# A change to a kernel

A Trainium2 kernel in raw Bass. Each change is traced through the code before it is run; then its result is given, and at the end why.

## The inputs

From the reference program:

~~~python
D_MODEL = 1024
BATCH = 1
SEQ = 512
DEPTH = 1
DEC_BATCH = 8
DEC_SEQ = 8
PAST_LEN = 4096
PAGE_SIZE = 128
PLE_DIM = 256
MIX_WIDTH = D_MODEL
MLSTM_WIDTH = MIX_WIDTH // 2
MLSTM_HEADS = 4
MLSTM_DH = MLSTM_WIDTH // MLSTM_HEADS
MLSTM_CHUNK = 64
POOL_WIDTH = MIX_WIDTH - MLSTM_WIDTH
POOL_WINDOWS = (2, 4, 8, 16)
POOL_GROUPS = len(POOL_WINDOWS)
POOL_GDIM = POOL_WIDTH // POOL_GROUPS
POOL_BUF = max(POOL_WINDOWS) - 1
IN_COLS = 4 * MLSTM_WIDTH + 2 * MLSTM_HEADS + POOL_WIDTH
N_EXPERTS = 64
TOP_K = 8
N_EXPERT_GROUPS = 8
TOPK_GROUPS = 4
EXPERT_FF = 256
SHARED_FF = 256
ROUTED_SCALE = 2.5
MOE_BLOCK = 1024
NORM_EPS = 1e-6
kernel_name = "hymba_mlstm_pool_moe_ple_step"
~~~

The reference program's inputs, by name, type and shape:

~~~text
x_prompt: float32 [1, 512, 1024]
x_sample: float32 [8, 8, 1024]
p_prompt: float32 [1, 1, 512, 256]
p_sample: float32 [1, 8, 8, 256]
state_C: float32 [1, 8, 4, 128, 128]
state_n: float32 [1, 8, 4, 128]
state_m: float32 [1, 8, 4]
state_pool: float32 [1, 8, 15, 512]
norm_mix_g: float32 [1, 1024]
w_in: float32 [1, 1024, 2568]
b_igate: float32 [1, 4]
b_fgate: float32 [1, 4]
head_norm_g: float32 [1, 512]
w_pool: float32 [1, 4, 128, 128]
pool_scale: float32 [1, 512]
w_out: float32 [1, 1024, 1024]
norm_ffn_g: float32 [1, 1024]
router_w: float32 [1, 1024, 64]
router_bias: float32 [1, 64]
ex_w1: float32 [1, 64, 1024, 256]
ex_w3: float32 [1, 64, 1024, 256]
ex_w2: float32 [1, 64, 256, 1024]
sh_w1: float32 [1, 1024, 256]
sh_w3: float32 [1, 1024, 256]
sh_w2: float32 [1, 256, 1024]
norm_ple_g: float32 [1, 1024]
w_ple_gate: float32 [1, 1024, 1024]
w_ple_proj: float32 [1, 256, 1024]
final_norm_g: float32 [1024]
~~~

## The kernel

This version passes the check below. Parts that the changes do not touch are left out, as marked.

~~~python
from contextlib import ExitStack
import concourse.bass as bass
# ... lines 3 to 15 stand in the diff
    g = []
    for i in range(NT):
        g += [(("x1T", i, 0), "v"), (("x1T", i, 1), "s")]
    g += [(("g", 0), "v"), (("g", 1), "v")]
    g += [(("q", j, n), "s") for j in range(H) for n in range(2)]
# ... lines 21 to 44 left out
    g += wo(0) + wo(1) + norm2(0) + wo(2) + shared(0) + norm2(1) + wo(3) + shared(1) + norm2(2)
    g += wo(4) + shared(2) + norm2(3)
    g += [(("pT", i), "s") for i in range(NT)]
    g += shared(3) + norm2(4)
    g += [(("pj", i, n), "s") for i in range(2) for n in range(2)]
# ... lines 50 to 57 stand in the diff
                 norm_ffn_g, router_w, router_bias, ex_w1, ex_w3, ex_w2, sh_w1, sh_w3, sh_w2,
                 norm_ple_g, w_ple_gate, w_ple_proj, final_norm_g,
                 y_prompt, y_sample, C_prompt, n_prompt, m_prompt, pool_prompt,
                 C_sample, n_sample, m_sample, pool_sample):
    _, SEQ, DM = x_prompt.shape
    NB, DS, _ = x_sample.shape
    H = state_C.shape[2]
    NE = ex_w1.shape[1]
    FF = ex_w1.shape[3]
    PLE = p_prompt.shape[3]
    R = state_pool.shape[2]
    NP_ = SEQ // P
    NT = NP_ + 1
    NS = NB * DS
    T = SEQ + NS
    TH = T // 2
    KT = DM // P
    MW = H * P
    DE = P + 1
    ROWS = [P] * NP_ + [NS]
# ... lines 78 to 81 left out
    K = 8
    PASSES = -(-T // P)
    NEX = NE + 2
    assert (SEQ, NS, DM, H, NE, FF, PLE, R) == (512, 64, 1024, 4, 64, 256, 256, 15)
# ... lines 86 to 90 left out
    with ctx:
        def sb(name, shape, dt=F32):
            return ctx.enter_context(nc.sbuf_tensor(name, shape, dt))
        def sem(name):
            return ctx.enter_context(nc.semaphore(name))
# ... lines 96 to 102 stand in the diff
        mixT = mixpj[:, 0:KT * T].rearrange("p (c t) -> p c t", t=T)
        proj = mixpj[:, :].rearrange("p (i n) -> p i n", n=DM)
        ring = sb("ring", [P, 2, KT * 512])
        g_a = sb("g_a", [P, DM])
        g_b = sb("g_b", [P, DM])
        ident = sb("ident", [P, P])
        tri = sb("tri", [P, P])
        before = sb("before", [P, P])
        onesf = sb("onesf", [P, P])
        iotaf = sb("iotaf", [P, P])
        iotap = sb("iotap", [P, P])
        small = sb("small", [P, 32])
        eps_c, neg_half = small[:, 0:1], small[:, 1:2]
        gate_b = small[:, 2:3]
        hn_g = small[:, 4:8]
# ... lines 118 to 123 stand in the diff
        used = {"mixer": 0, "experts": 0}
        def carve(phase, n, at=None):
            if at is None:
                at = used[phase]
                used[phase] += n
                assert used[phase] <= ARENA
            return arena[:, at:at + n], at
        def mx(n):
            return carve("mixer", n)[0]
        def ex(n):
            return carve("experts", n)[0]
# ... lines 135 to 191 left out
        for _ in range(2):
            w13.append(ex(2 * KT * FF).rearrange("p (w c f) -> p w c f", w=2, f=FF))
            w2s.append(ex(2 * DM).rearrange("p (c n) -> p c n", n=DM))
        xg = [ex(DM) for _ in range(2)]
# ... lines 196 to 207 stand in the diff
        rbias = ex(NE)
        rw = arena[:, og_at:og_at + KT * NE].rearrange("p (c e) -> p c e", e=NE)
        p_at = og_at + KT * NE
        ptile = arena[:, p_at:p_at + NT * PLE].rearrange("p (i n) -> p i n", n=PLE)
# ... lines 212 to 227 stand in the diff
        bank = [ctx.enter_context(nc.psum_tensor(f"bank{k}", [P, 512], F32)) for k in range(8)]
        s_x = [sem(f"s_xin{i}") for i in range(NT)]
        s_small = sem("s_small")
        s_ga, s_gb = sem("s_ga"), sem("s_gb")
        s_ring = [sem("s_ring0"), sem("s_ring1")]
        s_wg = sem("s_wg")
        s_state = sem("s_state")
        s_c0 = sem("s_c0")
        s_const = sem("s_const")
        filled = sem("filled")
# ... lines 238 to 243 stand in the diff
        s_dif, s_exp, s_msk, s_pt = sem("s_dif"), sem("s_exp"), sem("s_msk"), sem("s_pt")
        s_difs, s_exps, s_msks, s_vb, s_place = (sem(n) for n in ("s_difs", "s_exps", "s_msks", "s_vb", "s_place"))
        s_sqh, s_var, s_pw, s_ha = sem("s_sqh"), sem("s_var"), sem("s_pw"), sem("s_ha")
        s_stat = sem("s_stat")
        s_sh, s_p, s_rt = sem("s_sh"), sem("s_p"), sem("s_rt")
        s_x1 = sem("s_x1")
        s_silu_sh, s_hsh = sem("s_silu_sh"), sem("s_hsh")
        s_xsd = [sem("s_xsd0"), sem("s_xsd1")]
        s_sel0 = sem("s_sel0")
        s_np = sem("s_np")
        s_carried = sem("s_carried")
        s_w13 = [sem("s_w13a"), sem("s_w13b")]
        s_w2 = [sem("s_w2a"), sem("s_w2b")]
        s_gather = [sem("s_gather0"), sem("s_gather1")]
        s_scatter = [sem("s_scatter0"), sem("s_scatter1")]
        (s_cols, s_onehot, s_index, s_h, s_xgT0, s_out1, s_silu, s_xgT1, s_hT, s_out0,
# ... lines 260 to 267 stand in the diff
        GROUPS = psum_groups(NT, H, KT)
        AT = {key: n for n, (key, _) in enumerate(GROUPS)}
        ORD, seen = {}, {"v": 0, "s": 0}
        for key, e in GROUPS:
            seen[e] += 1
            ORD[key] = (e, seen[e])
        def free_bank(pe, *key):
# ... lines 275 to 278 left out
            return bank[g % 8]
        def full_bank(eng, *key):
            eng.wait_ge(filled, AT[key] + 1)
            return bank[AT[key] % 8]
        def after(eng, *key):
            eng.wait_ge(filled, AT[key] + 1)
        def wait_drained(eng, *key):
            e, n = ORD[key]
            eng.wait_ge(drained[e], n)
        progress = {"v": 0, "s": 0}
        def drain(e, ins, *key):
            progress[e] += 1
            assert ORD[key] == (e, progress[e]), (key, ORD[key], progress[e])
            ins.then_inc(drained[e], 1)
# ... lines 293 to 306 left out
        def _(sp):
            xin = [x_prompt[0, P * i:P * i + P, :] for i in range(NP_)] + [x_sample.rearrange("b t d -> (b t) d")]
            sp.dma_start(x[:, 0, :], xin[0]).then_inc(s_x[0], 16)
            sp.dma_start(g_a[:, :], bc(norm_mix_g[0])).then_inc(s_ga, 16)
            for i in range(1, NT):
                sp.dma_start(x[0:ROWS[i], i, :], xin[i]).then_inc(s_x[i], 16)
            wi = w_in[0].rearrange("(p c) n -> p c n", c=KT)
            sp.wait_ge(s_const, 1)
# ... lines 315 to 347 left out
            sp.dma_start(g_b[:, :], bc(norm_ffn_g[0])).then_inc(s_gb, 16)
# ... lines 349 to 379 left out
            sp.dma_start(rw, router_w[0].rearrange("(p c) e -> p c e", c=KT)).then_inc(s_rt, 16)
            sp.dma_start(rbias, bc(router_bias[0])).then_inc(s_rt, 16)
            def load_expert(j, w1, w3, w2, s13, s2):
                sp.dma_start(w13[j][:, 0], w1.rearrange("(p c) f -> p c f", c=KT)).then_inc(s13, 16)
                sp.dma_start(w13[j][:, 1], w3.rearrange("(p c) f -> p c f", c=KT)).then_inc(s13, 16)
# ... lines 385 to 390 left out
            sp.wait_ge(s_xs, NT)
            sp.dma_start(g_a[:, :], bc(norm_ple_g[0])).then_inc(s_ga, 16)
            for i in range(NT):
                if i == NT - 1:
                    load_chunk("pj")
                sp.wait_ge(s_xs, NT + i + 1)
# ... lines 397 to 402 stand in the diff
            sp.wait_ge(s_np, 1)
            passes = sp.value_load(np_i[0:1, 0:1], min_val=1, max_val=PASSES)
            with sp.Fori(2, passes * NE, 2) as n:
                for j in range(2):
                    e = sp.snap((n + j) % NE)
                    sp.wait_ge(s_mm1, n + j - 1)
                    sp.dma_start(w13[j][:, 0], ex_w1[0, bass.ds(e, 1)].rearrange("a (p c) f -> p (a c) f", c=KT)
                                 ).then_inc(s_w13[j], 16)
                    sp.dma_start(w13[j][:, 1], ex_w3[0, bass.ds(e, 1)].rearrange("a (p c) f -> p (a c) f", c=KT)
                                 ).then_inc(s_w13[j], 16)
# ... lines 413 to 418 stand in the diff
                sp.dma_start(yout[i], og[i % 2][0:ROWS[i], :]).then_inc(s_yo[i % 2], 16)
            sp.wait_ge(s_yo[0], 16 * 3)
            sp.wait_ge(s_yo[1], 16 * 2)
        @block.gpsimd
        def _(pool):
            n_step = [0]
            def link(ins):
                n_step[0] += 1
                ins.then_inc(pool_step, 1)
                pool.wait_ge(pool_step, n_step[0])
            pool.memset(wg, 0.0).then_inc(s_const, 1)
            pool.memset(eps_c, EPS)
            pool.memset(neg_half, -0.5)
# ... lines 432 to 439 left out
            pool.affine_select(out=ident[:, :], in_=ident[:, :], compare_op=ALU.not_equal, fill=1.0, base=0,
                               pattern=[[-1, P]], channel_multiplier=1).then_inc(s_const, 1)
# ... lines 442 to 445 left out
            pool.affine_select(out=tri[:, :], in_=tri[:, :], compare_op=ALU.is_ge, fill=0.0, base=0,
                               pattern=[[1, P]], channel_multiplier=-1)
            pool.affine_select(out=before[:, :], in_=before[:, :], compare_op=ALU.is_ge, fill=0.0, base=-1,
                               pattern=[[1, P]], channel_multiplier=-1)
            pool.affine_select(out=sel4, in_=sel4, compare_op=ALU.not_equal, fill=1.0, base=0,
                               pattern=[[-1, H], [0, P]], channel_multiplier=1)
            link(pool.affine_select(out=bmask[:, 0:NB], in_=bmask[:, 0:NB], compare_op=ALU.is_ge, fill=0.0, base=0,
                                    pattern=[[-DS, NB]], channel_multiplier=1))
            pool.affine_select(out=bmask[:, 0:NB], in_=bmask[:, 0:NB], compare_op=ALU.is_ge, fill=0.0, base=DS - 1,
                               pattern=[[DS, NB]], channel_multiplier=-1)
            bd3 = bd.rearrange("p (b t) -> p b t", t=DS)
            pool.affine_select(out=bd3, in_=tri[0:NS, 0:NS].rearrange("p (b t) -> p b t", t=DS),
# ... lines 458 to 467 stand in the diff
                r = ROWS[i]
                pool.wait_ge(s_sq, count + i + 1)
# ... lines 470 to 475 stand in the diff
                if g == 0:
                    wait_drained(pool, "buf")
                else:
                    pool.wait_ge(s_pooled, g)
                src = uext[:, g, :]
                at = 0
                for k in range(g + 1):
# ... lines 483 to 485 left out
                    ins = pool.tensor_tensor(dst[:, at:EXT], src[:, at:EXT], src[:, at - w:EXT - w], ALU.add)
# ... lines 487 to 499 left out
            pool.tensor_tensor(Ds, Ds, bd.unsqueeze(1).to_broadcast([NS, H, NS]), ALU.mult).then_inc(s_msks, 1)
            for n, (r, i0, i1) in enumerate(((P, 0, NP_), (NS, NP_, NT))):
                pool.wait_ge(s_var, n + 1)
                nh = neg_half[0:r, :].unsqueeze(2).to_broadcast([r, i1 - i0, H])
                pool.tensor_tensor(fac[0:r, 3, i0:i1, :], fac[0:r, 2, i0:i1, :], nh, ALU.pow).then_inc(s_pw, 1)
            wait_drained(pool, "haT", NT - 1)
            pool.wait_ge(s_stat, 16 * STORES)
# ... lines 507 to 528 stand in the diff
                pool.wait_ge(s_index, base + n)
                wait_on_its_own()
                pool.indirect_dma_start(xg[b], None, xs_dram,
                                        bass.IndirectOffsetOnAxis(slot[k][:, 0:1], 0),
                                        bounds_check=T - 1, oob_is_err=False).then_inc(s_gather[b], 16)
            pool.wait_ge(s_np, 1)
            passes = pool.value_load(np_i[0:1, 0:1], min_val=1, max_val=PASSES)
            with pool.Fori(0, passes, 1) as r:
                gather(r * NEX, 1, 0, 0)
                gather(r * NEX, 2, 1, 1)
                with pool.Fori(0, NE, 4) as n:
                    for j in range(4):
                        pool.wait_ge(s_pxt, r * (NE + 1) + n + (j + 1))
# ... lines 542 to 569 stand in the diff
                r = ROWS[i]
                act.activation(junk[0:r, :], x[0:r, i, :], ACT.Square, accum_out=ss[0:r, i:i + 1]).then_inc(s_sq, 1)
                act.wait_ge(s_sq, n)
            for i in range(NT + 1):
                if i < NT:
                    act.wait_ge(s_x[i], 16)
                    square(i, i + 1)
                if i >= 1:
                    b = full_bank(act, "x1T", i - 1, 1)
                    r = ROWS[i - 1]
                    drain("s", act.copy(xT[:, 4:8, tok(i - 1)], b[:, :].rearrange("p (c t) -> p c t", t=P)[:, :, 0:r]),
# ... lines 581 to 585 left out
            for j in range(H):
                for n in range(2):
                    b = full_bank(act, "q", j, n)
                    drain("s", act.mul(qT[:, j, TH * n:TH * n + TH], b[:, 0:TH], float(P) ** -0.5), "q", j, n)
# ... lines 590 to 592 left out
            for j in range(H):
                for n in range(2):
                    b = full_bank(act, "k", j, n)
                    drain("s", act.copy(kT[:, j, TH * n:TH * n + TH], b[:, 0:TH]), "k", j, n)
            act.wait_ge(s_small, 16 * 5)
            for j in range(H):
                for n in range(2):
                    b = full_bank(act, "mix", j, n)
                    drain("s", act.activation(mixT[:, H + j, TH * n:TH * n + TH], b[:, 0:TH], ACT.Copy,
                                              scale=pl_s[:, j:j + 1]), "mix", j, n)
            b = full_bank(act, "pp")
            drain("s", act.copy(ppo, b[0:R, :]), "pp")
            b = full_bank(act, "ps")
            drain("s", act.copy(pso, b[0:NS, :]), "ps")
            for h in range(H):
# ... lines 608 to 612 left out
                drain("s", act.activation(so[:, h, :], b[:, :], ACT.Tanh, scale=0.5), "o", h)
                for i in range(NP_):
                    b = full_bank(act, "num", h, i)
                    drain("s", act.copy(nb[:, i, h, :], b[:, 0:DE]), "num", h, i)
# ... lines 617 to 624 left out
            for h in range(H):
                b = full_bank(act, "Cp", h)
                drain("s", act.copy(Cp[:, h, :], b[:, 0:DE]), "Cp", h)
            b = full_bank(act, "kns")
            drain("s", act.copy(kws, b[0:NS, :].rearrange("p (h d) -> p h d", d=P)), "kns")
            b = full_bank(act, "o", 4)
            drain("s", act.activation(so[0:NS, 4, :], b[0:NS, :], ACT.Tanh, scale=0.5), "o", 4)
            b = full_bank(act, "nT")
            drain("s", act.copy(numT, b[:, 0:H * NS].rearrange("p (h t) -> p h t", t=NS)), "nT")
            b = full_bank(act, "nTt")
            drain("s", act.copy(nb[0:NS, NP_, :, 0:P], b[0:NS, :].rearrange("p (h d) -> p h d", d=P)), "nTt")
            wait_drained(act, "nTt")
            for h in range(H):
                ins = act.activation(junk[0:NS, 0:P], nb[0:NS, NP_, h, 0:P], ACT.Square,
                                     accum_out=fac[0:NS, 0, NP_, h:h + 1])
# ... lines 640 to 643 left out
            drain("s", act.copy(nout[0:H, P:2 * P], b[0:H, P:2 * P]), "nout")
# ... lines 645 to 647 left out
            def x2t(i):
                r = ROWS[i]
                b = full_bank(act, "x2T", i, 1)
                drain("s", act.copy(xT[:, 4:8, tok(i)], b[:, :].rearrange("p (c t) -> p c t", t=P)[:, :, 0:r]),
                      "x2T", i, 1)
                b = full_bank(act, "r", i)
                drain("s", act.activation(sc_[0:r, i, :], b[0:r, 0:NE], ACT.Tanh, scale=0.5), "r", i)
# ... lines 655 to 658 left out
            def sht(i):
                r = ROWS[i]
                b = full_bank(act, "shT", i)
                drain("s", act.copy(hT[:, :, 0:r], b[:, 0:2 * P].rearrange("p (c t) -> p c t", t=P)[:, :, 0:r]),
# ... lines 663 to 677 left out
            for i in range(NT):
                b = full_bank(act, "pT", i)
                r = ROWS[i]
                drain("s", act.copy(pT[:, :, tok(i)], b[:, 0:2 * P].rearrange("p (c t) -> p c t", t=P)[:, :, 0:r]),
# ... lines 682 to 684 left out
            def pj(i):
                r = ROWS[i]
                for n in range(2):
                    b = full_bank(act, "pj", i, n)
                    drain("s", act.copy(proj[0:r, i, 512 * n:512 * n + 512], b[0:r, :]), "pj", i, n)
# ... lines 690 to 694 left out
            def xg_half(base, n, b):
                act.wait_ge(s_pxt, base + n)
                act.copy(xgT[b][:, 4:8, :], bank[1][:, :].rearrange("p (c t) -> p c t", t=P)).then_inc(s_xgT1, 1)
            act.wait_ge(s_np, 1)
            passes = act.value_load(np_i[0:1, 0:1], min_val=1, max_val=PASSES)
            with act.Fori(0, passes, 1) as r:
                xg_half(r * (NE + 1), 1, 0)
                with act.Fori(0, NE, 4) as n:
                    for j in range(4):
# ... lines 704 to 706 left out
                        act.activation(hs, bank[2][:, 0:FF], ACT.Silu).then_inc(s_silu, 1)
                        xg_half(r * (NE + 1) + n, j + 2, 1 - b)
                        act.wait_ge(s_pht, blk)
                        act.copy(hT, bank[4][:, 0:2 * P].rearrange("p (c t) -> p c t", t=P)).then_inc(s_hT, 1)
                        act.wait_ge(s_mm2, blk)
# ... lines 712 to 733 stand in the diff
            def link(ins):
                n_step[0] += 1
                ins.then_inc(dve_step, 1)
                dve.wait_ge(dve_step, n_step[0])
            def swizzled(row, r):
                return row[0:r, :].rearrange("t (c p) -> t p c", p=P)
            def normalise(i, dst, g, count):
                r = ROWS[i]
                dve.wait_ge(s_rstd, count + i + 1)
                dve.scalar_tensor_tensor(out=swizzled(dst, r), in0=x[0:r, i, :].rearrange("t (p c) -> t p c", c=KT),
                                         scalar=rstd[0:r, i:i + 1],
                                         in1=g[0:r, :].rearrange("t (p c) -> t p c", c=KT),
                                         op0=ALU.mult, op1=ALU.mult).then_inc(s_xs, 1)
            def turned(key, i):
                b = full_bank(dve, key, i, 0)
                r = ROWS[i]
                drain("v", dve.tensor_copy(xT[:, 0:4, tok(i)],
# ... lines 751 to 760 left out
            for n in range(2):
# ... lines 762 to 764 left out
                drain("v", dve.tensor_scalar(r_f[:, c], b[32:32 + H, 0:TH], gate_b[32:32 + H, :], None, ALU.add),
# ... lines 766 to 771 left out
            dve.wait_ge(s_const, 3)
# ... lines 773 to 788 left out
            dve.wait_ge(s_const, 3)
            for j in range(H):
                for n in range(2):
# ... lines 792 to 799 left out
                    drain("v", ins, "u", j, n)
# ... lines 801 to 804 left out
            drain("v", ins, "buf")
# ... lines 806 to 824 left out
            for i in range(NT):
                b = full_bank(dve, "v", i)
                r = ROWS[i]
                drain("v", dve.tensor_copy(v[0:r, i, :, 0:P], b[0:r, :].rearrange("p (h d) -> p h d", d=P)), "v", i)
# ... lines 829 to 833 left out
            drain("v", dve.tensor_copy(anat[0:NS, :, NP_, :], nat[0:NS, :, NP_, :]), "nat")
# ... lines 835 to 837 left out
            for h in range(H):
# ... lines 839 to 842 left out
                for j in range(NP_):
                    dve.tensor_scalar(D[:, BLK[j]:BLK[j + 1]], b[:, P * j:SEQ], anat[:, 0, j, h:h + 1], 0.0,
                                      ALU.subtract, ALU.max).then_inc(s_dif, 1)
                dve.wait_ge(s_dif, NP_ * h + NP_)
                drain("v", dve.memset(small[0:1, 30:31], 0.0), "Mb", h)
                if h:
                    after(dve, "num", h - 1, NP_ - 1)
                for j in range(NP_):
                    b = full_bank(dve, "S", h, j)
                    dve.wait_ge(s_msk, NP_ * h + j + 1)
                    drain("v", dve.tensor_tensor(PT[:, BLK[j]:BLK[j + 1]], b[:, 0:SEQ - P * j],
                                                 D[:, BLK[j]:BLK[j + 1]], ALU.mult), "S", h, j)
                wait_drained(dve, "S", h, NP_ - 1)
                dve.memset(small[0:1, 30:31], 0.0).then_inc(s_pt, NP_)
            def factors(n, r, i0, i1):
# ... lines 858 to 865 left out
                dve.tensor_scalar(f[2], f[2], 1.0 / P, EPS, ALU.mult, ALU.add).then_inc(s_var, 1)
                dve.wait_ge(s_pw, n + 1)
                link(dve.scalar_tensor_tensor(out=f[5], in0=f[3], scalar=0.5, in1=f[1], op0=ALU.mult, op1=ALU.mult))
            for k in range(2):
# ... lines 870 to 875 left out
                drain("v", dve.tensor_copy(fwb[:, hh2, :], ms[:, :, 2 * NS:2 * NS + NB]), "Ms", k)
# ... lines 877 to 880 left out
            drain("v", dve.tensor_tensor(PTs, b[0:NS, 0:H * NS].rearrange("p (h t) -> p h t", t=NS), Ds, ALU.mult), "Ss")
            for h in range(H):
# ... lines 883 to 885 left out
                drain("v", dve.tensor_tensor(kw[:, h % 2], b[:, :].rearrange("p (j d) -> p j d", d=P),
# ... lines 887 to 891 left out
            drain("v", dve.tensor_copy(C0[:, :, :, P], b[:, 0:NB * H].rearrange("p (b h) -> p b h", h=H)), "n0")
# ... lines 893 to 895 left out
            drain("v", ins, "nqs")
            wait_drained(dve, "nqs")
            link(dve.tensor_reduce(nb[0:NS, NP_, :, P], nq9, AX.X, ALU.add))
            for h in range(H):
# ... lines 900 to 904 left out
                for c in range(3):
# ... lines 906 to 911 left out
                    drain("v", ins, "C", h, c)
            wait_drained(dve, "nTt")
            factors(1, NS, NP_, NT)
            def turn_ha(i):
                b = full_bank(dve, "haT", i)
                r = ROWS[i]
                drain("v", dve.tensor_tensor(
# ... lines 919 to 935 left out
            def add_x(key, i):
                r = ROWS[i]
                for n in range(2):
                    b = full_bank(dve, key, i, n)
                    c = slice(512 * n, 512 * n + 512)
                    drain("v", dve.tensor_tensor(x[0:r, i, c], b[0:r, :], x[0:r, i, c], ALU.add), key, i, n)
                wait_drained(dve, key, i, 1)
            def x1(i):
                add_x("wo", i)
                dve.memset(small[0:1, 30:31], 0.0).then_inc(s_x1, 1)
# ... lines 946 to 950 left out
            def x2t(i):
# ... lines 952 to 957 left out
                drain("v", dve.tensor_tensor(hh[0:r, :], b[0:r, FF:2 * FF], hs[0:r, :], ALU.mult), "sh", i)
                wait_drained(dve, "sh", i)
                dve.memset(small[0:1, 30:31], 0.0).then_inc(s_hsh, 1)
# ... lines 961 to 1002 left out
            dve.wait_ge(s_const, 4)
# ... lines 1004 to 1019 left out
            link(dve.tensor_tensor(by_group(t1_), by_group(t1_), spread(g4[6]), ALU.add))
            for i in range(NT):
                dve.max(top[:, i, :], t1_[:, i, :])
            link(dve.memset(small[0:1, 30:31], 0.0))
            for i in range(NT):
                dve.match_replace(out=t2_[:, i, :], in_to_replace=top[:, i, :], in_values=t1_[:, i, :],
                                  imm_value=2 * NEG)
            link(dve.memset(small[0:1, 30:31], 0.0))
            link(dve.tensor_tensor(sel_, t1_, t2_, ALU.not_equal))
            link(dve.tensor_tensor(gt_, sc_, sel_, ALU.mult))
            link(dve.tensor_reduce(g4[7][:, :, 0], gt_, AX.X, ALU.add))
            link(dve.reciprocal(g4[7][:, :, 1], g4[7][:, :, 0]))
            link(dve.memset(sel_[NS:P, NP_, :], 0.0))
# ... lines 1033 to 1084 stand in the diff
                one_hot(r * NEX, 2, 1, 1)
                index(r * NEX, 1, 0)
                index(r * NEX, 2, 1)
                xg_half(r * (NE + 1), 1, 0)
                with dve.Fori(0, NE, 4) as n:
                    for j in range(4):
                        b = j % 2
                        blk = r * NE + n + (j + 1)
                        one_hot(r * NEX + n, j + 3, b, n + (j + 2))
                        dve.wait_ge(s_silu, blk)
                        dve.scalar_tensor_tensor(out=hh, in0=bank[2][:, FF:2 * FF], scalar=gate[j][:, 0:1], in1=hs,
# ... lines 1096 to 1098 left out
                        dve.wait_ge(s_mm2, blk)
                        dve.wait_ge(s_scatter[b], r * (NE // 2 * 16) + n * 8 + (j // 2 + 1) * 16)
                        dve.tensor_copy(og[b][:, 512:DM], bank[6][:, :]).then_inc(s_out1, 1)
                dve.wait_ge(s_onehot, r * NEX + NEX)
                dve.tensor_scalar(iotap[:, :], iotap[:, :], float(P), None, ALU.add).then_inc(s_place, 1)
# ... lines 1104 to 1107 left out
            def embed(i):
                r = ROWS[i]
                wait_drained(dve, "gt", i, 1)
                g = gsig[i % 2][0:r, :]
                link(dve.scalar_tensor_tensor(out=g, in0=g, scalar=1.0, in1=proj[0:r, i, :],
# ... lines 1113 to 1140 stand in the diff
                r = ROWS[i]
                for n in range(2):
                    b = free_bank(pe, key, i, n)
                    for c in range(4):
                        s = (4 * n + c) * P
                        ins = pe.transpose(b[:, P * c:P * c + r], src[0:r, s:s + P], ident[0:r, 0:r])
                    ins.then_inc(filled, 1)
# ... lines 1148 to 1151 left out
            pe.wait_ge(s_const, 2)
            for i in range(NT):
                pe.wait_ge(s_xs, i + 1)
# ... lines 1155 to 1162 left out
            for name in ("q", "k", "u"):
                chunk_in(pe, name)
                w = chunk(name).rearrange("p (c n) -> p c n", n=512)
                for j in range(H):
                    for n in range(2):
                        b = free_bank(pe, name, j, n)
                        reduce_over(b[:, 0:TH], lambda c: w[:, c, P * j:P * j + P],
                                    lambda c: xT[:, c, TH * n:TH * n + TH], KT).then_inc(filled, 1)
# ... lines 1171 to 1296 left out
            def norm2(i):
                r = ROWS[i]
                pe.wait_ge(s_xs, NT + i + 1)
# ... lines 1300 to 1303 left out
                reduce_over(b[0:r, 0:NE], lambda c: xT[:, c, tok(i)], lambda c: rw[:, c, :], KT).then_inc(filled, 1)
# ... lines 1305 to 1358 left out
            b = free_bank(pe, "pos")
            for i in range(NT + 1):
                for k in range(min(i + 1, NT)):
                    ins = pe.matmul(b[:, NE * i:NE * i + NE], before[:, :] if k == i else onesf[:, :], sel_[:, k, :],
                                    start=(k == 0), stop=(k == min(i, NT - 1)))
# ... lines 1364 to 1372 stand in the diff
                pe.wait_ge(s_gather[b], gathers)
                for c in range(8):
                    ins = pe.transpose(bank[c // 4][:, P * (c % 4):P * (c % 4) + P], xg[b][:, P * c:P * c + P],
                                       ident[:, :])
                ins.then_inc(s_pxt, 1)
            wait_drained(pe, "pos")
            wait_drained(pe, "pj", NT - 1, 1)
            pe.wait_ge(s_np, 1)
            passes = pe.value_load(np_i[0:1, 0:1], min_val=1, max_val=PASSES)
            with pe.Fori(0, passes, 1) as r:
                pick(r * NEX, 1, 0)
                pe.wait_ge(s_index, r * NEX + 1)
                pick(r * NEX, 2, 1)
                turn_rows(r * HG + 16, 0)
                with pe.Fori(0, NE, 4) as n:
                    for j in range(4):
# ... lines 1389 to 1402 left out
                        pe.wait_ge(s_index, r * NEX + n + (j + 2))
                        pick(r * NEX + n, j + 3, b)
                        pe.wait_ge(s_hT, blk)
                        pe.wait_ge(s_w2[b], r * (NE // 2 * 16) + n * 8 + (j // 2 + 1) * 16)
                        for half in range(2):
                            for c in range(2):
                                ins = pe.matmul(bank[5 + half][:, :], hT[:, c, :],
                                                w2s[b][:, c, 512 * half:512 * half + 512], start=(c == 0),
                                                stop=(c == 1))
                        ins.then_inc(s_mm2, 1)
            pe.wait_ge(s_out0, passes * NE)
            pe.wait_ge(s_out1, passes * NE)
# ... lines 1415 to 1424 stand in the diff
                    chunk_in(pe, f"gt{n}")
                    b = free_bank(pe, "gt", i, n)
                    w = chunk(f"gt{n}").rearrange("p (c n) -> p c n", n=512)
                    reduce_over(b[0:r, :], lambda c: xT[:, c, tok(i)], lambda c: w[:, c, :], KT
# ... lines 1429 to 1458 left out
~~~

## The check

Each version is built for the chip and then run in the instruction-level simulator with its race detector on. The run must end, and the outputs must be finite and agree with the reference within bounds. A version can fail by a data race, a semaphore race, a deadlock, NaN or inf, wrong values, a read of memory that it has not written, or a refusal by the build. The simulator fills memory that was never written with NaN and refuses most reads of bytes that still belong to an earlier tile.

## Change 1, to the kernel above

~~~diff
--- before.py
+++ after.py
@@ -3,13 +3,14 @@
 from concourse import mybir
 F32 = mybir.dt.float32
 I32 = mybir.dt.int32
+BF16 = mybir.dt.bfloat16
 ALU = mybir.AluOpType
 ACT = mybir.ActivationFunctionType
 AX = mybir.AxisListType
 P = 128
 EPS = 1e-6
 NEG = -1e30
-FAR = 100000
+FAR = 1 << 14
 ROUTED_SCALE = 2.5
 WINDOWS = (2, 4, 8, 16)
 def psum_groups(NT, H, KH):
@@ -50,8 +51,11 @@
     g += shared(4)
     g += [(("pj", i, n), "s") for i in range(2, NT) for n in range(2)]
     g += [(("pos",), "v")]
-    for i in range(NT):
-        g += [(("x3T", i, 0), "v"), (("x3T", i, 1), "s"), (("gt", i, 0), "s"), (("gt", i, 1), "s")]
+    for i in range(NT + 1):
+        if i < NT:
+            g += [(("x3T", i, 0), "v"), (("x3T", i, 1), "s")]
+        if i:
+            g += [(("gt", i - 1, 0), "s"), (("gt", i - 1, 1), "s")]
     return g
 def decoder_step(nc, x_prompt, x_sample, p_prompt, p_sample, state_C, state_n, state_m, state_pool,
                  norm_mix_g, w_in, b_igate, b_fgate, head_norm_g, w_pool, pool_scale, w_out,
@@ -96,7 +100,7 @@
         def tok(i):
             return slice(P * i, P * i + ROWS[i])
         xs_dram = nc.dram_tensor("xs_dram", [T, DM], F32).ap()
-        ex_dram = nc.dram_tensor("ex_dram", [T * K, DM], F32).ap()
+        y_dram = nc.dram_tensor("y_dram", [T + P, DM], F32).ap()
         x = sb("x", [P, NT, DM])
         xT = sb("xT", [P, KT, T])
         mixpj = sb("mixpj", [P, NT * DM])
@@ -118,6 +122,8 @@
         pl_s = small[:, 8:12]
         ss = sb("ss", [P, NT])
         rstd = sb("rstd", [P, NT])
+        ssf = sb("ssf", [P, NT])
+        rstdf = sb("rstdf", [P, NT])
         junk = sb("junk", [P, DM])
         ARENA = 25503
         arena = sb("arena", [P, ARENA])
@@ -196,12 +202,14 @@
         xgT = [ex(DM).rearrange("p (c t) -> p c t", t=P) for _ in range(2)]
         og_at = used["experts"]
         og = [ex(DM) for _ in range(2)]
-        onehot = [ex(NT * P).rearrange("p (i t) -> p i t", t=P) for _ in range(2)]
+        onehot = [ex(NT * P // 2).bitcast(BF16).rearrange("p (i t) -> p i t", t=P) for _ in range(2)]
         hs = ex(FF)
         hh = ex(FF)
         hT = ex(2 * P).rearrange("p (c t) -> p c t", t=P)
         NC = 4 * NT
         table = ex((NEX + 3) * NC).rearrange("p (e c) -> p e c", c=NC)
+        tplace = table[:, :, 0:NT]
+        tpick = table[:, :, NT:NC].bitcast(BF16).rearrange("p e (i c) -> p e i c", c=6)
         cols = [ex(NC) for _ in range(2)]
         sc_, bi_, t1_, t2_, sel_, gt_ = (ex(NT * NE).rearrange("p (i e) -> p i e", e=NE) for _ in range(6))
         gs_ = ex(8 * NT * NG).rearrange("p (k i g) -> p k i g", i=NT, g=NG)
@@ -212,16 +220,17 @@
         pT = arena[:, p_at + NT * PLE:p_at + NT * PLE + 2 * T].rearrange("p (c t) -> p c t", t=T)
         lower = ex(NG * NG).rearrange("p (a b) -> p a b", b=NG)
         top = ex(NT * K).rearrange("p (i k) -> p i k", k=K)
-        keys = ex(NT * K).rearrange("p (i k) -> p i k", k=K)
+        place5 = [c[:, 0:NT] for c in cols]
+        pick6 = [c[:, NT:NC].bitcast(BF16).rearrange("p (i c) -> p i c", i=NT) for c in cols]
         xs2 = xg
         xs3 = [a.rearrange("p c t -> p (c t)") for a in xgT]
-        cg = [arena[:, k * DM:(k + 1) * DM] for k in range(K)]
-        gsig = [arena[:, (K + k) * DM:(K + k + 1) * DM] for k in range(2)]
-        tokf = sb("tokf", [P, NT])
-        toki = sb("toki", [P, NT], I32)
-        ebase = sb("ebase", [P, NE])
-        keyi = sb("keyi", [P, NT, K], I32)
-        slot = [sb(f"slot{k}", [P, 2], I32) for k in range(4)]
+        gsig = [arena[:, k * DM:(k + 1) * DM] for k in range(2)]
+        partf = sb("partf", [P, NT])
+        tilef = sb("tilef", [P, NT])
+        toki = sb("toki", [P, 2 * NT], I32)
+        binf = sb("binf", [P, 1])
+        token = [sb(f"token{k}", [P, 1]) for k in range(2)]
+        slot = [sb(f"slot{k}", [P, 1], I32) for k in range(4)]
         gate = [sb(f"gate{k}", [P, 1]) for k in range(4)]
         np_f = sb("np_f", [1, 4])
         np_i = sb("np_i", [1, 1], I32)
@@ -238,6 +247,7 @@
         drained = {"v": sem("drained_v"), "s": sem("drained_s")}
         s_sq = sem("s_sq")
         s_rstd = sem("s_rstd")
+        s_sqf, s_rstdf = sem("s_sqf"), sem("s_rstdf")
         s_xs = sem("s_xs")
         s_abs, s_ln, s_mrow, s_em = sem("s_abs"), sem("s_ln"), sem("s_mrow"), sem("s_em")
         s_wsum, s_pooled = sem("s_wsum"), sem("s_pooled")
@@ -260,8 +270,8 @@
          s_psel, s_pxt, s_mm1, s_pht, s_mm2) = (sem(n) for n in (
              "s_cols", "s_onehot", "s_index", "s_h", "s_xgT0", "s_out1", "s_silu", "s_xgT1", "s_hT", "s_out0",
              "s_psel", "s_pxt", "s_mm1", "s_pht", "s_mm2"))
-        s_cg = [sem(f"s_cg{k}") for k in range(K)]
-        s_x2 = sem("s_x2")
+        s_ydram = sem("s_ydram")
+        s_token = sem("s_token")
         s_x3, s_y = sem("s_x3"), sem("s_y")
         s_yo = [sem("s_yo0"), sem("s_yo1")]
         dve_step, act_step, pool_step = sem("dve_step"), sem("act_step"), sem("pool_step")
@@ -397,6 +407,9 @@
                 sp.dma_start(xs_dram[P * i:P * i + ROWS[i], :], xs2[i % 2][0:ROWS[i], :]).then_inc(s_xsd[i % 2], 16)
             sp.dma_start(g_b[:, :], bc(final_norm_g)).then_inc(s_gb, 16)
             load_chunk("gt0")
+            for i in range(NT):
+                wait_drained(sp, "y", i, 1)
+                sp.dma_start(y_dram[P * i:P * i + ROWS[i], :], x[0:ROWS[i], i, :]).then_inc(s_ydram, 16)
             after(sp, "y", NT - 1, 1)
             load_expert(1, ex_w1[0, 1], ex_w3[0, 1], ex_w2[0, 1], s_w13[1], s_w2[1])
             load_chunk("gt1")
@@ -413,6 +426,10 @@
                     sp.wait_ge(s_mm2, n + j - 1)
                     sp.dma_start(w2s[j], ex_w2[0, bass.ds(e, 1)].rearrange("a (c p) n -> p (a c) n", p=P)
                                  ).then_inc(s_w2[j], 16)
+            for b in range(2):
+                sp.wait_ge(s_scatter[b], passes * (NE // 2 * 16) + 16)
+            for i in range(NT):
+                sp.dma_start(x[0:ROWS[i], i, :], y_dram[P * i:P * i + ROWS[i], :]).then_inc(s_x[i], 16)
             yout = [y_prompt[0, P * i:P * i + P, :] for i in range(NP_)] + [y_sample.rearrange("b t d -> (b t) d")]
             for i in range(NT):
                 sp.wait_ge(s_y, i + 1)
@@ -458,10 +475,13 @@
                                compare_op=ALU.is_ge, fill=0.0, base=0, pattern=[[-DS, NB], [0, DS]],
                                channel_multiplier=1)
             pool.iota(rcnt_i, pattern=[[0, H], [1, 16]], base=1, channel_multiplier=0)
-            pool.iota(toki[:, :], pattern=[[P, NT]], base=-FAR, channel_multiplier=1)
+            pool.iota(toki[:, 0:NT], pattern=[[0, NT]], base=0, channel_multiplier=1)
+            pool.iota(toki[:, NT:2 * NT], pattern=[[P, NT]], base=-FAR, channel_multiplier=0)
             link(pool.iota(iotai, pattern=[[1, P]], base=0, channel_multiplier=0))
             pool.tensor_copy(rcnt, rcnt_i)
-            pool.tensor_copy(tokf[:, :], toki[:, :])
+            pool.tensor_copy(tilef[:, :], toki[:, NT:2 * NT])
+            link(pool.tensor_copy(partf[:, :], toki[:, 0:NT]))
+            pool.tensor_scalar(binf[:, :], partf[:, 0:1], float(T), None, ALU.add)
             link(pool.tensor_copy(iotaf[:, :], iotai))
             pool.tensor_copy(iotap[:, :], iotaf[:, :]).then_inc(s_const, 1)
             def rms(i, count):
@@ -470,6 +490,12 @@
                 link(pool.tensor_scalar(ss[0:r, i:i + 1], ss[0:r, i:i + 1], 1.0 / DM, EPS, ALU.mult, ALU.add))
                 pool.tensor_tensor(rstd[0:r, i:i + 1], ss[0:r, i:i + 1], neg_half[0:r, :], ALU.pow
                                    ).then_inc(s_rstd, 1)
+            def final_rms(i):
+                r = ROWS[i]
+                pool.wait_ge(s_sqf, i + 1)
+                link(pool.tensor_scalar(ssf[0:r, i:i + 1], ssf[0:r, i:i + 1], 1.0 / DM, EPS, ALU.mult, ALU.add))
+                pool.tensor_tensor(rstdf[0:r, i:i + 1], ssf[0:r, i:i + 1], neg_half[0:r, :], ALU.pow
+                                   ).then_inc(s_rstdf, 1)
             for i in range(NT):
                 rms(i, 0)
             for g in range(H):
@@ -507,22 +533,24 @@
             link(pool.memset(lower, 1.0))
             pool.affine_select(out=lower, in_=lower, compare_op=ALU.is_ge, fill=0.0, base=-1,
                                pattern=[[1, NG], [-1, NG]], channel_multiplier=0)
-            link(pool.memset(table[:, NE:NEX + 3, :], 0.0))
-            pool.memset(table[:, NE:NEX + 3, 0:NT], -1.0).then_inc(s_const, 1)
+            link(pool.memset(table[:, :, :], 0.0))
+            pool.memset(tplace[:, NE:NEX + 3, :], -1.0)
+            pool.tensor_copy(tpick[:, :, :, 0], partf[:, :].unsqueeze(1).to_broadcast([P, NEX + 3, NT]))
+            pool.tensor_copy(tpick[:, :, :, 1], tilef[:, :].unsqueeze(1).to_broadcast([P, NEX + 3, NT])
+                             ).then_inc(s_const, 1)
             for i in range(NT):
                 rms(i, NT)
             for k in range(2):
                 pool.wait_ge(s_xsd[k], 16 * (3 - k))
             after(pool, "x2T", NT - 1, 1)
             pool.memset(xg[0], 0.0)
-            for k in (2, 3):
-                pool.memset(slot[k][:, :], FAR)
             link(pool.memset(xg[1], 0.0))
             for b in range(2):
-                pool.indirect_dma_start(ex_dram, bass.IndirectOffsetOnAxis(slot[2 + b][:, 1:2], 0), xg[b], None,
-                                        bounds_check=T * K - 1, oob_is_err=False).then_inc(s_scatter[b], 16)
+                pool.dma_start(y_dram[T + P // 2 * b:T + P // 2 * (b + 1), :], xg[b][0:P // 2, :]
+                               ).then_inc(s_scatter[b], 16)
             for b in range(2):
                 pool.wait_ge(s_scatter[b], 16)
+            pool.wait_ge(s_ydram, 16 * NT)
             def wait_on_its_own():
                 pool.sem_inc(s_carried, 1)
             def gather(base, n, k, b):
@@ -542,28 +570,17 @@
                         gather(r * NEX + n, j + 3, (j + 2) % 4, j % 2)
                         pool.wait_ge(s_out0, r * NE + n + (j + 1))
                         pool.wait_ge(s_out1, r * NE + n + (j + 1))
+                        pool.wait_ge(s_scatter[1 - j % 2], r * (NE // 2 * 16) + n * 8 + (1 + (j + 1) // 2) * 16)
                         wait_on_its_own()
-                        pool.indirect_dma_start(ex_dram, bass.IndirectOffsetOnAxis(slot[j][:, 1:2], 0),
-                                                og[j % 2], None, bounds_check=T * K - 1,
-                                                oob_is_err=False).then_inc(s_scatter[j % 2], 16)
+                        pool.indirect_dma_start(y_dram, bass.IndirectOffsetOnAxis(slot[j][:, 0:1], 0),
+                                                og[j % 2], None, compute_op=ALU.add).then_inc(s_scatter[j % 2], 16)
                 pool.wait_ge(s_pxt, (r + 1) * (NE + 1))
-            for b in range(2):
-                pool.wait_ge(s_scatter[b], passes * (NE // 2 * 16) + 16)
-            pool.wait_ge(s_mm2, passes * NE)
-            wait_on_its_own()
-            for i in range(NT):
-                for k in range(K):
-                    if i:
-                        pool.wait_ge(s_x2, K * (i - 1) + k + 1)
-                    r = ROWS[i]
-                    pool.indirect_dma_start(cg[k][0:r, :], None, ex_dram,
-                                            bass.IndirectOffsetOnAxis(keyi[0:r, i, k:k + 1], 0),
-                                            bounds_check=T * K - 1, oob_is_err=False).then_inc(s_cg[k], 16)
-                if i:
-                    rms(i - 1, 2 * NT)
-            rms(NT - 1, 2 * NT)
-            for i in range(NT):
-                rms(i, 3 * NT)
+            for i in range(4):
+                rms(i, 2 * NT)
+            final_rms(0)
+            rms(4, 2 * NT)
+            for i in range(1, NT):
+                final_rms(i)
         @block.scalar
         def _(act):
             def square(i, n):
@@ -712,22 +729,37 @@
                         act.wait_ge(s_scatter[b], r * (NE // 2 * 16) + n * 8 + (j // 2 + 1) * 16)
                         act.copy(og[b][:, 0:512], bank[5][:, :]).then_inc(s_out0, 1)
                 act.wait_ge(s_xgT1, (r + 1) * (NE + 1))
-            for i in range(NT):
-                r = ROWS[i]
-                act.wait_ge(s_x2, K * (i + 1))
+            def square3(i):
+                act.wait_ge(s_x[i], 32)
                 square(i, 2 * NT + i + 1)
-                b = full_bank(act, "x3T", i, 1)
-                drain("s", act.copy(xT[:, 4:8, tok(i)], b[:, :].rearrange("p (c t) -> p c t", t=P)[:, :, 0:r]),
-                      "x3T", i, 1)
+            def final_square(i):
+                r = ROWS[i]
+                act.wait_ge(s_x3, i + 1)
+                act.activation(junk[0:r, :], x[0:r, i, :], ACT.Square, accum_out=ssf[0:r, i:i + 1]).then_inc(s_sqf, 1)
+                act.wait_ge(s_sqf, i + 1)
+            def gates(i):
+                r = ROWS[i]
                 for n in range(2):
                     b = full_bank(act, "gt", i, n)
                     if i >= 2 and n == 0:
                         act.wait_ge(s_x3, i - 1)
                     drain("s", act.activation(gsig[i % 2][0:r, 512 * n:512 * n + 512], b[0:r, :], ACT.Tanh,
                                               scale=0.5), "gt", i, n)
-            for i in range(NT):
-                act.wait_ge(s_x3, i + 1)
-                square(i, 3 * NT + i + 1)
+            square3(0)
+            for i in range(NT):
+                r = ROWS[i]
+                if i + 1 < NT:
+                    square3(i + 1)
+                b = full_bank(act, "x3T", i, 1)
+                drain("s", act.copy(xT[:, 4:8, tok(i)], b[:, :].rearrange("p (c t) -> p c t", t=P)[:, :, 0:r]),
+                      "x3T", i, 1)
+                if i:
+                    gates(i - 1)
+                if i >= 2:
+                    final_square(i - 2)
+            gates(NT - 1)
+            final_square(NT - 2)
+            final_square(NT - 1)
         @block.vector
         def _(dve):
             n_step = [0]
@@ -1033,52 +1065,43 @@
             dve.memset(small[0:1, 30:31], 0.0).then_inc(s_sel0, 1)
             link(dve.tensor_tensor(gt_, gt_, g4[7][:, :, 1:2].to_broadcast([P, NT, NE]), ALU.mult))
             add_x("y", 4)
-            tb4 = table[:, 0:NE, :].rearrange("p e (c i) -> p c i e", i=NT)
-            dve.tensor_scalar(tb4[:, 3], gt_, ROUTED_SCALE, None, ALU.mult)
-            dve.tensor_copy(tb4[:, 1], tokf[:, :].unsqueeze(2).to_broadcast([P, NT, NE]))
+            link(dve.tensor_scalar(gt_, gt_, ROUTED_SCALE, None, ALU.mult))
+            for k in range(3):
+                part = tpick[:, 0:NE, :, 2 + k].rearrange("p e i -> p i e")
+                link(dve.tensor_copy(part, gt_))
+                if k < 2:
+                    link(dve.tensor_tensor(gt_, gt_, part, ALU.subtract))
             b = full_bank(dve, "pos")
             pos = b[:, 0:NT * NE].rearrange("p (i e) -> p i e", e=NE)
-            counts = b[:, NT * NE:(NT + 1) * NE]
-            link(dve.tensor_tensor_scan(ebase[:, :], onesf[:, 0:NE], counts, 0.0, ALU.mult, ALU.add))
-            link(dve.scalar_tensor_tensor(out=ebase[:, :], in0=ebase[:, :], scalar=-float(FAR), in1=counts,
-                                          op0=ALU.add, op1=ALU.subtract))
-            dve.tensor_tensor(t2_, pos, ebase[:, :].unsqueeze(1).to_broadcast([P, NT, NE]), ALU.add)
             dve.tensor_scalar(t1_, pos, 1.0, None, ALU.add)
             drain("v", dve.tensor_reduce(np_f[0:1, 0:1], b[0:1, NT * NE:(NT + 1) * NE], AX.X, ALU.max), "pos")
             wait_drained(dve, "pos")
-            dve.tensor_copy(tb4[:, 2], t2_)
             link(dve.tensor_tensor(t1_, t1_, sel_, ALU.mult))
-            link(dve.tensor_scalar(tb4[:, 0], t1_, -1.0, None, ALU.add))
+            link(dve.tensor_scalar(tplace[:, 0:NE, :].rearrange("p e i -> p i e"), t1_, -1.0, None, ALU.add))
             link(dve.tensor_scalar(np_f[0:1, 1:2], np_f[0:1, 0:1], P + 0.5, 1.0, ALU.is_gt, ALU.add))
             for k in range(2, PASSES):
                 link(dve.tensor_scalar(np_f[0:1, 2:3], np_f[0:1, 0:1], k * P + 0.5, None, ALU.is_gt))
                 link(dve.tensor_tensor(np_f[0:1, 1:2], np_f[0:1, 1:2], np_f[0:1, 2:3], ALU.add))
             dve.tensor_copy(np_i[0:1, 0:1], np_f[0:1, 1:2]).then_inc(s_np, 1)
-            link(dve.scalar_tensor_tensor(out=t2_.rearrange("p i e -> p (i e)"), in0=t2_.rearrange("p i e -> p (i e)"),
-                                          scalar=float(FAR + 1), in1=sel_.rearrange("p i e -> p (i e)"),
-                                          op0=ALU.add, op1=ALU.mult))
-            for i in range(NT):
-                dve.max(keys[:, i, :], t2_[:, i, :])
-            link(dve.memset(small[0:1, 30:31], 0.0))
-            link(dve.tensor_scalar(keyi[:, :, :], keys, -1.0, None, ALU.add))
             def one_hot(base, n, b, e):
                 dve.tensor_copy(cols[b], table[:, bass.ds(e, 1), :].rearrange("p a c -> p (a c)")
                                 ).then_inc(s_cols, 1)
                 dve.wait_ge(s_cols, base + n)
                 for i in range(NT):
-                    ins = dve.tensor_scalar(onehot[b][:, i, :], iotap[:, :], cols[b][:, i:i + 1], None, ALU.is_equal)
+                    ins = dve.tensor_scalar(onehot[b][:, i, :], iotap[:, :], place5[b][:, i:i + 1], None, ALU.is_equal)
                 ins.then_inc(s_onehot, 1)
             def index(base, n, k):
                 dve.wait_ge(s_psel, base + n)
-                dve.tensor_copy(gate[k][:, :], bank[7][:, 2:3])
-                dve.tensor_scalar(slot[k][:, :], bank[7][:, 0:2], float(FAR), None, ALU.add).then_inc(s_index, 1)
+                dve.tensor_reduce(token[k % 2][:, :], bank[7][:, 0:2], AX.X, ALU.add).then_inc(s_token, 1)
+                dve.tensor_reduce(gate[k][:, :], bank[7][:, 2:5], AX.X, ALU.add)
+                dve.wait_ge(s_token, base + n)
+                dve.tensor_scalar(slot[k][:, :], token[k % 2][:, :], float(FAR), binf[:, :], ALU.add, ALU.min
+                                  ).then_inc(s_index, 1)
             def xg_half(base, n, b):
                 dve.wait_ge(s_pxt, base + n)
                 dve.tensor_copy(xgT[b][:, 0:4, :], bank[0][:, :].rearrange("p (c t) -> p c t", t=P)
                                 ).then_inc(s_xgT0, 1)
             dve.wait_ge(s_np, 1)
-            for b in range(2):
-                dve.wait_ge(s_scatter[b], 16)
             passes = dve.value_load(np_i[0:1, 0:1], min_val=1, max_val=PASSES)
             with dve.Fori(0, passes, 1) as r:
                 one_hot(r * NEX, 1, 0, 0)
@@ -1113,28 +1136,29 @@
                                               op0=ALU.add, op1=ALU.mult))
                 dve.scalar_tensor_tensor(out=x[0:r, i, :], in0=g, scalar=0.5, in1=x[0:r, i, :],
                                          op0=ALU.mult, op1=ALU.add).then_inc(s_x3, 1)
+            def final(i):
+                r = ROWS[i]
+                dve.wait_ge(s_rstdf, i + 1)
+                if i >= 2:
+                    dve.wait_ge(s_yo[i % 2], 16 * (i // 2))
+                dve.scalar_tensor_tensor(out=og[i % 2][0:r, :], in0=x[0:r, i, :], scalar=rstdf[0:r, i:i + 1],
+                                         in1=g_b[0:r, :], op0=ALU.mult, op1=ALU.mult).then_inc(s_y, 1)
             dve.wait_ge(s_ga, 32)
             dve.wait_ge(s_gb, 32)
-            for i in range(NT):
-                r = ROWS[i]
-                for k in range(K):
-                    dve.wait_ge(s_cg[k], 16 * (i + 1))
-                    dve.tensor_tensor(x[0:r, i, :], x[0:r, i, :], cg[k][0:r, :], ALU.add).then_inc(s_x2, 1)
-                    dve.wait_ge(s_x2, K * i + k + 1)
-                if i >= 2:
-                    after(dve, "x3T", i - 2, 1)
-                normalise(i, xs3[i % 2], g_a, 2 * NT)
+            normalise(0, xs3[0], g_a, 2 * NT)
+            for i in range(NT):
+                if i + 1 < NT:
+                    if i:
+                        after(dve, "x3T", i - 1, 1)
+                    normalise(i + 1, xs3[(i + 1) % 2], g_a, 2 * NT)
                 turned("x3T", i)
                 if i:
                     embed(i - 1)
+                if i >= 2:
+                    final(i - 2)
             embed(NT - 1)
-            for i in range(NT):
-                r = ROWS[i]
-                dve.wait_ge(s_rstd, 3 * NT + i + 1)
-                if i >= 2:
-                    dve.wait_ge(s_yo[i % 2], 16 * (i // 2))
-                dve.scalar_tensor_tensor(out=og[i % 2][0:r, :], in0=x[0:r, i, :], scalar=rstd[0:r, i:i + 1],
-                                         in1=g_b[0:r, :], op0=ALU.mult, op1=ALU.mult).then_inc(s_y, 1)
+            final(NT - 2)
+            final(NT - 1)
         @block.tensor
         def _(pe):
             def turn(key, i, src):
@@ -1364,9 +1388,8 @@
             ins.then_inc(filled, 1)
             def pick(base, n, b):
                 pe.wait_ge(s_onehot, base + n)
-                c = cols[b].rearrange("p (c i) -> p c i", i=NT)
                 for i in range(NT):
-                    ins = pe.matmul(bank[7][:, 0:3], onehot[b][:, i, :], c[:, 1:4, i], start=(i == 0),
+                    ins = pe.matmul(bank[7][:, 0:5], onehot[b][:, i, :], pick6[b][:, i, 0:5], start=(i == 0),
                                     stop=(i == NT - 1))
                 ins.then_inc(s_psel, 1)
             def turn_rows(gathers, b):
@@ -1415,10 +1438,14 @@
             pe.wait_ge(s_xgT0, passes * (NE + 1))
             pe.wait_ge(s_xgT1, passes * (NE + 1))
             pe.wait_ge(s_index, passes * NEX)
-            for i in range(NT):
-                r = ROWS[i]
-                pe.wait_ge(s_xs, 2 * NT + i + 1)
-                turn("x3T", i, xs3[i % 2])
+            for i in range(NT + 1):
+                if i < NT:
+                    pe.wait_ge(s_xs, 2 * NT + i + 1)
+                    turn("x3T", i, xs3[i % 2])
+                if i == 0:
+                    continue
+                i -= 1
+                r = ROWS[i]
                 wait_drained(pe, "x3T", i, 0)
                 wait_drained(pe, "x3T", i, 1)
                 for n in range(2):
~~~

### Trace

1. The hunks in order.
 - BF16 is added; FAR becomes 16384.
 - The "gt" groups shift one tile behind "x3T".
 - `ex_dram` [T*K] becomes `y_dram` [T+P, DM] = [704, 1024].
 - ssf and rstdf are added; onehot and columns NT:NC of table are bitcast to BF16; keys, keyi, tokf, cg and ebase go; partf, tilef, binf and token come.
 - Semaphores: s_sqf, s_rstdf, s_ydram and s_token come; s_cg and s_x2 go.
 - SP stores x into y_dram, and reloads it after the loop.
 - Pool: new iotas, table fill, two plain stores into the tail, accumulate scatters, final_rms.
 - ACT and DVE tails are pipelined.
 - DVE splits the gates into three bf16 parts; index() is rewritten.
 - PE pick uses bf16 operands, N=5.

2. Table layout. NC = 4*5 = 20 floats. tplace is columns 0:5; columns 5:20 are 15 floats = 30 bf16 = (i=5, c=6). onehot takes 5*128/2 = 320 floats = 640 bf16. The counts agree. The bitcast of a strided slice `table[:, :, NT:NC]` has last-dim step 1, and the row starts are 4-byte aligned. pick reads c 0:5, which is part, tile, g0, g1, g2.

3. Exactness. partf is 0..127, exact in bf16. tilef is 128i-16384: -16384, -16256 (127*128), and so on down to -15872; each is under 8 significant bits times 128, hence exact. FAR = 1<<14 explains itself. The matmul gives the token as part + tile - FAR; adding FAR gives the token. An empty slot gives 0 + 0 + 16384, and min with binf = 576 + p gives 576..703, inside y_dram's 704 rows. Gates in three bf16 parts give about 24 bits.

4. Do two rows of one scatter share an index? Real tokens are unique within one expert and pass. Empty slots go to T+p, unique per partition. So no duplicates occur in one DMA, as the Trainium skill's DMA page demands of accumulating scatters.

5. Gather with bounds_check=T-1: indices 576..703 exceed 575 and are skipped, so xg keeps its old rows. xg was zeroed by the two memsets, so it is finite. Their gate is 0, and the scatter adds 0 * finite to the tail. The tail is written by two stores of 64 rows at 576 and 640. xg's two zeroed halves are the source: `link(pool.memset(xg[1]...` waits pool_step on the second memset only. Is xg[0]'s memset done before its DMA reads it? The first memset precedes without a semaphore of its own. The old code had exactly this order for its scatter source. Pool's completion is in order per core, and the link is on a later instruction of the same engine covering the same partitions, so each core finishes the first before the second. Closed.

6. Do accumulates to the same row overlap across experts? Before scatter j, pool waits s_scatter[1-j%2]. Take r=0, n=0. j=0: s_scatter[1] >= (1+0)*16 = 16, the initial store. j=1: s_scatter[0] >= (1+1)*16 = 32, scatter 0. j=2: s_scatter[1] >= (1+1)*16 = 32, scatter 1. j=3: s_scatter[0] >= 48, scatter 2. n=4, j=0: s_scatter[1] >= 32+16 = 48, scatter 3 (initial, 1, 3). This is right. For r=1, n=0, j=0: 512+16 = 528 = initial + 32 scatters. Right. Scatter j-2 was covered transitively by j-1 having waited. So there is one in flight.

7. Do the y_dram initial stores precede? SP stores x after `wait_drained(sp, "y", i, 1)`, and pool waits s_ydram >= 80 before the loop. y drains are in order on DVE, and (y,i,1) follows (y,i,0). s_ydram has five DMAs waited on in full. Within SP's program the loop `wait_drained(sp, "y", 4, 1)` stands before the expert 1 load and gt1. add_x("y", 4) is issued in DVE ahead of "pos" and needs PE y, which depends on hT of the shared y path. "after(sp,"y",NT-1,1)" was already there, so the new wait adds only DVE's drain of the same group. DVE's add_x("y",4) needs nothing from chunk gt1. No cycle is printed.

8. x reload. SP waits s_scatter[b] >= passes*512+16 for both, then loads x from y_dram with s_x[i] up to 32. Who last touched x? The y_dram store reads it and add_x writes it, both finished before s_ydram. Does SP itself observe s_ydram? SP has no direct wait, but s_scatter's full count follows pool's wait on s_ydram. norm2 readers of x: squares for the ffn norm came before; normalise(i,.., NT) on DVE reads x before xs2, whose store fed the gathers; transitive.

9. ACT square3(i) waits s_x[i] >= 32 and counts s_sq 2*NT+i+1 = 11..15. rms(i, 2*NT) waits the same. junk is written by square3 and final_square on ACT alone, with each followed by its own wait: `act.wait_ge(s_sq, n)` and `act.wait_ge(s_sqf, i + 1)`. DVE normalise waits s_rstd 11.., and reads x; its ordering after SP's load runs through s_x, square and rms. Does embed(i) write x[i] while square3(i) reads it? It follows normalise(i). Closed.

10. xs3 = xgT. normalise(0) by DVE writes xgT[0] after the loop; PE's last matmuls read xgT. The s_x load chain requires the last scatter, which requires s_out0/s_out1, which follow s_mm2 = all. Ordered. normalise(2) into xs3[0] waits after x3T(0,1) when i=1. normalise(1) at i=0 uses xs3[1] fresh. Matches.

11. gsig = arena[0:2048], formerly cg's place. These arena columns hold w13[0] (4096 floats). ACT gates write there after PE's last mm1; after x3T. SP's last w13 loads were consumed by mm1. og[0], written by final(0), was read by the last scatter on s_scatter[0]; s_scatter was waited by SP before the reload. Ordered. g_b reads follow s_gb 32.

12. Tail deadlock check. PE order: x3T0, x3T1, gt0, x3T2, gt1, ..., x3T4, gt3, gt4. GROUPS: i=0 x3T0; i=1 x3T1, gt0; and so on to i=5 gt4. It matches. ACT: square3(0), square3(1), x3T0; square3(2), x3T1, gates(0); square3(3), x3T2, gates(1), final_square(0); ... At i=4: x3T4, gates(3), final_square(2); then gates(4), final_square(3), final_square(4). DVE: norm0, norm1, x3T0; norm2, x3T1, embed0; norm3, x3T2, embed1, final0; norm4, x3T3, embed2, final1; x3T4, embed3, final2; embed4, final3, final4. Pool: rms0..3, final_rms0, rms4, final_rms1...
 - rms3 needs square3(3), which is ACT i=2 before final_square(0). Good.
 - final(0) on DVE needs final_rms(0), after rms3 and final_square(0). final_square(0) needs embed0, x3 >= 1, earlier. ACT reaches it after gates(1), which needs PE gt1, after x3T2 turned (normalise(2)). PE gt1 comes after `turn("x3T",2)`, fed by norm2. Good.
 - norm4 comes after final0 in DVE; it needs rms4, after final_rms0, and square3(4), ACT i=3 start. Good.
 - gates(2) n=0 waits s_x3 >= 1; gates(4) waits >= 3, embed2. Good.
 - gt chunks: load_chunk("gt0") and ("gt1") are in the ring already.
 - final(2) waits s_yo[0] >= 16: SP stores in order after s_y.

 Drain order in ACT: x3T(i,1), then gt(i-1,0), gt(i-1,1): equal to GROUPS' "s" order.

13. index(): DVE reads bank[7]. The first reduce increments s_token; after the wait the second instruction writes slot, then s_index. The gate write precedes the slot write on the same engine; its reader sits on DVE behind the next one_hot's wait on s_cols. Count: base+n with base r*NEX; does index run NEX = 66 times per pass? It runs for n=1, 2 and the loop's unprinted lines j+3, ending at 66. s_token equals s_index's count. Reuse of token[k%2] two calls later: the earlier slot instruction is on the same engine, and a later s_token wait lies between. The tensor_scalar with an int32 output and two scalars, an immediate and a pointer, is legal. PE's next pick writes bank 7 after `s_index`; `pick(2)` waits s_index r*NEX+1, after the gate reduce finished. Good.

14. slot[k] written by index n+4 while the scatter of block n reads slot[j]. Formerly the same tile was read in column 1 with the same lifetime. Index n=j+3 writes slot[(j+2)%4]: its former user is block two earlier, j-2. Its scatter must have been finished. At block j DVE waits `s_scatter[b] >= ... + (j//2+1)*16`, the scatter of block j-2, if index follows it. The index line, in lines 1096-1098, stands before that wait. For j=2, index(5, slot[0]) overwrites the slot scatter 0 reads. But pool's gather for j+3 waits s_index. If index precedes `dve.wait_ge(s_scatter[b]...)` in DVE, is scatter 0 complete? In block j=1 DVE waited s_scatter[1] only. Under the old code the same question stood against slot[:,1:2], so this line's order is unaltered.

 Now the removed memsets and DVE's removed wait `s_scatter[b] >= 16`: slots 2 and 3 are no longer pre-read, and og is no longer touched by the first stores. Nothing is left for that wait to guard.

15. The bf16 parts: `tpick[:, 0:NE, :, 2+k]` writes all 128 partitions. For the last tile, gt_ = sc_*sel_ on partitions 64..127 was computed before `link(dve.memset(sel_[NS:P, NP_, :]...`, and `sc_[0:r...]` with r=64 does not write these rows. Did the old tb4[:,3] copy the same gt_ into a matmul operand? Yes, over all rows, so a NaN there would already spread through 0*NaN; the lines left out evidently define sc_. The padding column 5 is zeroed by the table memset and never picked. Is pool's table fill ordered before DVE's tpick writes? s_const's increment is on the last tensor_copy, and DVE waits s_const 4 at its selection start. The memset of tplace and the first copy finish earlier on the same core. Good.

 The `pos` matmul reads sel_, and pos remains; `t1_` on rows 64..127 is finite times zero.

16. PE with bf16: both operands bf16, output fp32 bank. DVE writes onehot bf16 from fp32 comparison. cols copies fp32 raw bits: table and cols are F32, and bf16 pairs as fp32 patterns pass through a plain fp32 copy. Pair (part, tile), (g0, g1), (g2, 0): the high half is tile, g1 or 0. A zero high half with nonzero g2 low makes a subnormal fp32. Is it flushed? The Trainium skill's scalar-operand page covers raw bits in bit-vector mode and calls subnormals linear in the ALU, which suggests no flush; it does not speak of fp32 copy plainly. g1 may be any sign; no NaN exponents. g2 lost would cost only 2^-17 relative.

17. The accumulate DMA passes no bounds_check; indices lie in 0..703. compute_op=ALU.add from Pool is SWDGE, as the DMA page requires.

18. Race on y_dram: SP's reload reads after both full counts. The final two scatters are waited on. The riskiest access is the accumulate scatter chain, closed by `pool.wait_ge(s_scatter[1 - j % 2], ...)`. DVE's index stands, unprinted, before the scatter wait. The forecast is a pass.

Verdict before the run: it passes the check (chance of passing: 70 in 100).

### Result

The version failed with a data race.

~~~text
RaceCondition: Single-core race (core 0)
WRITE(arena) without proper synchronization with prior op READ(arena) which is DVE instruction #232, but this WRITE is only synchronized with DVE instructions through #231.
Prior Instruction I-1554 : DVE TensorTensor wait:S[filled]>=157 out=[dt.float32@arena_set+19328:[[25503, 128], [1, 256]]] in=[dt.float32@bank2_set+256:[[512, 128], [1, 256]], dt.float32@arena_set+19072:[[25503, 128], [1, 256]]] op=AluOpType.mult  update:S[drained_v]++1
Current Instruction I-889 : ACT TensorCopy wait:S[filled]>=166 out=[dt.float32@arena_set+18432:[[25503, 128], [576, 2], [1, 128]]] in=[dt.float32@bank5_set:[[512, 128], [1, 256]]]  update:S[drained_s]++1
~~~

## Trying a fix

ACT's I-889 copies `pT[:, :, tok(2)]`, while DVE's I-1554 reads `hs` at 19072 and writes `hh` at 19328. In the arena `og_at` is 16384, so `pT` starts at 16384+512+1280 = 18176 and ends at 19328. I-889's second run is 19008..19136 and meets `hs` in 19072..19136. Formerly `onehot` took 1280 floats and `hs` began at 19712; halving `onehot` pulled it 640 floats down onto `pT`. Nothing orders that ACT write after DVE's shared-expert read: #232 is missing. A repair has to keep `hs` past 19328. Reserving the freed 640 floats rather than the bare 256 also returns `hh`, `table`, the selection tiles and `top` to their proven offsets over the mixer tiles, whose carves are partly left out.

~~~diff
--- before.py
+++ after.py
@@ -204,4 +204,5 @@
         og = [ex(DM) for _ in range(2)]
         onehot = [ex(NT * P // 2).bitcast(BF16).rearrange("p (i t) -> p i t", t=P) for _ in range(2)]
+        ex(NT * P)
         hs = ex(FF)
         hh = ex(FF)
~~~

With the reserve, `pT` ends at 19328 and `hs` starts at 19712, as in the passing version, so the reported overlap is gone. By the printed carves the experts phase ends at 24308, below 25503. The remaining risk is the wider table memset, now at 20480..21860, which may likely meet a mixer tile, and the loop and pipelined tail, which this run never reached. A pass is somewhat more likely than not. Chance of passing: 66 in 100.

The patched version passed the check.

The run bears out the overlap, and the patch cures it: `hs` and `pT` now share no column, with no wait added. The try says that a repair "has to keep `hs` past 19328"; that holds only while `pT` stays where it is, a start at 19328 itself is enough, and moving `pT` to free columns would also part the two. It gives up the space that the bf16 `onehot` freed, 384 columns beyond the 256 needed. The passing check met no race from the wider table memset or the pipelined tail; whether the bare 256 would also pass, these tries do not show. The patched version was not run on a chip.

## Why change 1 failed

Views of one arena on the same partitions whose live ranges meet in time need disjoint columns. Views that share columns on the same partitions need an order, such as a wait or an explicit drain, that puts the last use of one before the first write of the other. Before the change no wait protected these lines. The larger `onehot` did, by leaving 384 spare columns between the end of `pT` and `hs`. A chip could be harmed too: ACT's copy may replace the first 64 columns of `hs` before DVE has read them (not run). A wait for that one read would not have been enough: in `psum_groups` the groups of `norm2(4)` stand between "pT" and the "pj" groups of tiles 2 to 4, so `hs` would be written over columns of `pT` that are still to be read. This last point is inferred from the order of the groups, since the lines that write `hs` and read `pT` are left out.

The trace in hindsight. Step 2 went wrong. It counted "onehot takes 5*128/2 = 320 floats = 640 bf16" and ended with "The counts agree", testing only whether the bitcast fits. No step visited the views placed by `og_at` and `p_at`, or asked what the smaller carve moves.

Step 14 also errs in "og is no longer touched by the first stores": the old first scatters read `xg[b]`, not `og`, and what they shared with DVE's loop was `slot[2 + b]`. Step 18 forecast a pass and looked for the risk in the scatter chain, which the message does not name.

To carry over. When a carved buffer shrinks in a bump-allocated arena, recompute the start of every buffer carved after it and compare its columns with those of each view placed by a hand-written offset, and of each view carved for another phase of the same arena, wherever both can be live at once.
